# A change to a kernel

A Trainium2 kernel in Tile. Each change is traced through the code before it is run; then its result is given, and at the end why.

## The inputs

From the reference program:

~~~python
D_MODEL = 2048
BATCH = 1
SEQ = 512
DEPTH = 1
CTX_LEN = 256
GRID_W = 64
N_DIR = 2
MIX_WIDTH = D_MODEL
GLA_HEADS = 4
GLA_WIDTH = MIX_WIDTH // 2
GLA_DV = GLA_WIDTH // GLA_HEADS
GLA_DK = GLA_DV // 2
GLA_LR = 16
GLA_NORMALIZER = 16.0
MLSTM_HEADS = 4
MLSTM_WIDTH = MIX_WIDTH - GLA_WIDTH
MLSTM_DV = MLSTM_WIDTH // MLSTM_HEADS
MLSTM_DK = MLSTM_DV // 2
CHUNK = 64
D_FF = 128 * ((8 * D_MODEL // 3 + 127) // 128)
CONV_K = 3
EPS = 1e-6
PROJ_SIZES = (GLA_HEADS * GLA_DK, GLA_HEADS * GLA_DK, GLA_WIDTH, GLA_WIDTH, GLA_LR,
              MLSTM_HEADS * MLSTM_DK, MLSTM_HEADS * MLSTM_DK, MLSTM_WIDTH, MLSTM_WIDTH,
              N_DIR * 2 * MLSTM_HEADS)
PROJ_WIDTH = sum(PROJ_SIZES)
PROJ_SPLITS = tuple(int(s) for s in np.cumsum(PROJ_SIZES)[:-1])
kernel_name = 'hymba_gla_mlstm_convffn_prefix_block'
_drawn_inputs = setup_inputs
def setup_inputs(seed: int = 0) -> dict:
    key = jax.random.key(seed)
    ks = jax.random.split(key, 20)
    f32 = jnp.float32
    L = DEPTH
    def nrm(k, shape, s):
        return jax.random.normal(k, shape, f32) * s
    gate_base = jnp.array([0.0, 3.0], f32)[None, None, :, None]
    return {
        'x': nrm(ks[0], (BATCH, SEQ, D_MODEL), 1.0),
        'c': nrm(ks[1], (BATCH, D_MODEL), 1.0),
        'ctx': nrm(ks[2], (BATCH, CTX_LEN, D_MODEL), 1.0),
        'c_ctx': nrm(ks[3], (D_MODEL,), 1.0),
        'w_mod': nrm(ks[4], (L, D_MODEL, 6 * D_MODEL), D_MODEL ** -0.5),
        'b_mod': nrm(ks[5], (L, 6 * D_MODEL), 0.01),
        'g_norm1': 1.0 + nrm(ks[6], (L, D_MODEL), 0.05),
        'g_norm2': 1.0 + nrm(ks[7], (L, D_MODEL), 0.05),
        'w_in': nrm(ks[8], (L, D_MODEL, PROJ_WIDTH), D_MODEL ** -0.5),
        'gla_w_lr': nrm(ks[9], (L, N_DIR, GLA_LR, GLA_HEADS * GLA_DK), GLA_LR ** -0.5),
        'gla_b_lr': nrm(ks[10], (L, N_DIR, GLA_HEADS * GLA_DK), 0.1),
        'mlstm_b_gate': gate_base + nrm(ks[11], (L, N_DIR, 2, MLSTM_HEADS), 0.1),
        'gla_g_norm': 1.0 + nrm(ks[12], (L, GLA_DV), 0.05),
        'mlstm_g_norm': 1.0 + nrm(ks[13], (L, MLSTM_DV), 0.05),
        'w_out': nrm(ks[14], (L, MIX_WIDTH, D_MODEL), MIX_WIDTH ** -0.5),
        'w_up': nrm(ks[15], (L, D_MODEL, 2 * D_FF), D_MODEL ** -0.5),
        'conv_w': nrm(ks[16], (L, CONV_K, CONV_K, D_FF), 1.0 / CONV_K),
        'conv_b': nrm(ks[17], (L, D_FF), 0.01),
        'w_down': nrm(ks[18], (L, D_FF, D_MODEL), D_FF ** -0.5),
        'g_final': 1.0 + nrm(ks[19], (D_MODEL,), 0.05),
    }
def setup_inputs(seed=0):
    import zlib
    import numpy as np
    out = dict(_drawn_inputs(seed))
    spreads = {}
    factors = {'b_mod': 2.802,
     'gla_b_lr': 2.848,
     'gla_g_norm': 3.113,
     'mlstm_g_norm': 4.485,
     'conv_b': 21.515}
    for name, (base, spread) in spreads.items():
        noise = np.random.default_rng([zlib.crc32(name.encode()), seed]).standard_normal(out[name].shape)
        drawn = base * np.exp(spread * noise) if base else spread * noise
        out[name] = __import__('jax').numpy.asarray(drawn.astype(out[name].dtype))
    for name, factor in factors.items():
        out[name] = (out[name] * factor).astype(out[name].dtype)
    return out
~~~

## The kernel

This version passes the check below. Parts that the changes do not touch are left out, as marked.

~~~python
from contextlib import ExitStack
import numpy as np
import concourse.bacc as bacc
import concourse.bass as bass
import concourse.tile as tile
from concourse import mybir
from concourse._compat import with_exitstack
from concourse.bass_utils import run_bass_kernel_spmd
F32 = mybir.dt.float32
F32R = mybir.dt.float32r
U8 = mybir.dt.uint8
AF = mybir.ActivationFunctionType
ALU = mybir.AluOpType
PSUM = bass.MemoryType.PSUM
P = 128
HW = 256
D = 2048
KT = D // P
KP = KT // 2
T = 512
TJ = T // P
TC = 256
CJ = TC // P
H = 4
DK = 128
DV = 256
ROWS, GW = 8, 64
FF = 5504
NF = FF // P
EPS = 1e-6
SCALE = DK ** -0.5
DECAY = 1.0 / 16.0
LEVELS = [1, 2, 4, 8, 16, 32, 64]
QUADS = [3] + [4] * 10
NQ = len(QUADS)
GLA_COLS = {"q": 0, "k": 512, "v": 1024, "g": 2048, "lr": 3072}
ML_COLS = {"q": 3088, "k": 3600, "v": 4112, "g": 5136, "lr": 6160}
C_ID, C_LS, C_US, C_SEG = (P * i for i in range(4))
C_SA = C_SEG + T
C_ONE = C_SA + 96
C_LO = C_ONE + 1
C_END = C_LO + 64
def constants():
    c = np.zeros((P, C_END), np.float32)
    i = np.arange(P)
    c[:, C_ID : C_ID + P] = np.eye(P)
    c[:, C_LS : C_LS + P] = i[:, None] > i[None, :]
    c[:, C_US : C_US + P] = i[:, None] < i[None, :]
    c[:, C_SEG : C_SEG + T] = np.arange(T) % P > 0
    c[:, C_SA : C_SA + 96] = i[:, None] % 32 == np.arange(96)[None, :] % 32
    c[:, C_ONE] = 1.0
    c[64:96, C_LO] = -1.0
    c[32:64, C_LO + 1] = c[97, C_LO + 1] = -1.0
    return c
def picks():
    c = np.zeros((96, P), np.float32)
    for t in range(2):
        for d in range(2):
            for r in range(4):
                c[[16 + 8 * d + 4 * t + r, 80 + 8 * d + 4 * t + r], 36 * t + 32 * d + r] = 1.0
    c[0:36, 72:108] = np.eye(36)
    return c
def masks():
    m = np.zeros((P, len(LEVELS), P), np.float32)
    a, z = np.arange(P)[:, None], np.arange(P)[None, :]
    for n, b in enumerate(LEVELS):
        m[:, n, :] = (a // (2 * b) == z // (2 * b)) & (a // b != z // b)
    return m
@with_exitstack
def block_kernel(ctx: ExitStack, tc: tile.TileContext, a: dict, out: bass.AP):
    nc = tc.nc
    V, S, G, PE = nc.vector, nc.scalar, nc.gpsimd, nc.tensor
    def pool(stack, name, bufs=1, space=None, waits="pool"):
        if space is None:
            return stack.enter_context(tc.tile_pool(name=name, bufs=bufs, reuse_waits=waits))
        return stack.enter_context(tc.tile_pool(name=name, bufs=bufs, space=space, reuse_waits=waits))
    def sub(o, x, y):
        V.tensor_tensor(out=o, in0=x, in1=y, op=ALU.subtract)
    def mul(o, x, y):
        V.tensor_tensor(out=o, in0=x, in1=y, op=ALU.mult)
    def add(o, x, y):
        V.tensor_tensor(out=o, in0=x, in1=y, op=ALU.add)
    cast = [None]
    def split(hi, lo, x):
        cast[0] = S.copy(hi, x).ins
        return V.tensor_tensor(out=lo, in0=x, in1=hi.bitcast(F32), op=ALU.subtract).ins
    pinned = [False]
    def mm(*args, **kw):
        ins = PE.matmul(*args, **kw)
        if pinned[0]:
            tc.keep_in_program_order(ins)
    def tr(*args):
        ins = PE.transpose(*args)
        if pinned[0]:
            tc.keep_in_program_order(ins)
    def mm3(o, ah, al, bh, bl, start, stop, **kw):
        mm(o, ah, bh, start=start, stop=False, **kw)
        mm(o, ah, bl, start=False, stop=False, **kw)
        mm(o, al, bh, start=False, stop=stop, **kw)
    keep = pool(ctx, "keep")
    cst = keep.tile([P, C_END], F32, name="cst")
    cols = keep.tile([P, 148], F32, name="cols")
    msk = keep.tile([P, len(LEVELS), P], U8, name="msk")
    mtot = keep.tile([P, 128], F32, name="mtot")
    eps = keep.tile([P, 128], F32, name="eps")[:, 0:1]
    modc = {n: keep.tile([P, KT], F32, name=f"mod{n}") for n in (2, 3, 4, 5)}
# ... lines 107 to 120 left out
    banks8 = []
    def cc(off, n=P, p=P):
        return cst[0:p, off : off + n]
    ident = cc(C_ID)
# ... lines 125 to 127 left out
    def acc(name, shape=(P, T)):
        return (banks8[0] if banks8 else psA).tile(list(shape), F32, name=name, tag="acc")
    def psb(name, shape=(P, T)):
        return banks8[0].tile(list(shape), F32, name=name, tag="acc") if banks8 else \
            psB.tile(list(shape), F32, name=name, tag="psb")
    def ytile(k, name, shape=(P, T), dtype=F32):
        return yp.tile(list(shape), dtype, name=name, tag=f"y{k}")
    def acttile(k, part, name):
        return actp.tile([P, T], F32R, name=name, tag=f"a{part}{k}")
    def mean_rsqrt(s, n, v, t, o):
        S.activation(t, s, AF.Ln, scale=1.0 / n, bias=eps[0 : s.shape[0], :])
        V.tensor_scalar(out=v, in0=s, scalar1=1.0 / n, scalar2=EPS, op0=ALU.mult, op1=ALU.add)
        S.activation(o, t, AF.Exp, scale=-0.5)
        V.scalar_tensor_tensor(out=t, in0=o, scalar=-0.5, in1=o, op0=ALU.mult, op1=ALU.mult)
        mul(t, t, v)
        V.scalar_tensor_tensor(out=o, in0=t, scalar=1.5, in1=o, op0=ALU.add, op1=ALU.mult)
# ... lines 144 to 146 left out
    def fill():
        credit[0] += rate[0]
        while credit[0] >= 1:
            credit[0] -= 1
            if fillers:
                fillers.pop(0)()
    def load_raw(src, name, n=2, w=512):
        raw = wts[0].tile([P, n, w], F32, name=f"raw_{name}", tag="raw")
        nc.sync.dma_start(raw, src)
        return raw
    def split_new(x, name, shape, at=1):
        hi = wts[at].tile([P, *shape], F32R, name=f"hi_{name}", tag=f"hi{at}")
        lo = wts[at + 1].tile([P, *shape], F32R, name=f"lo_{name}", tag=f"lo{at}")
        parted[0] = split(hi, lo, x)
        return hi, lo
    def load_split(src, name, n=2, w=512):
        raw = load_raw(src, name, n, w)
        with tc.high_priority():
            parts = split_new(raw, name, (n, w))
        fill()
        return parts
    def behind(queue):
        stack = ExitStack()
        for ins in queue:
            stack.enter_context(tc.issue_after(ins))
        return stack
    def load_sums(src, name, queue=()):
        x = load_raw(src, name).rearrange("p a (b c) -> p (a b) c", c=HW)
        s = wts[5].tile([P, 4, HW], F32, name=f"sum_{name}", tag="sum")
        with tc.high_priority(), behind(queue):
            plain = split_new(x[:, 0:3, :], f"a{name}", (3, HW), 3)
            add(s[:, 0:2, :], x[:, 0:3:2, :], x[:, 3:4, :].to_broadcast([P, 2, HW]))
            add(s[:, 2, :], s[:, 1, :], x[:, 0, :])
            add(s[:, 3, :], s[:, 2, :], x[:, 1, :])
            sums = split_new(s, f"b{name}", (4, HW))
        return plain, sums
    def unit_steps(src, name, xh, xl, accs, late=False, rates=None):
# ... lines 184 to 200 left out
    def unit(src, name, xh, xl, n=4, late=False, rates=None):
        accs = [acc(f"{name}_{i}") for i in range(n)]
        for _ in unit_steps(src, name, xh, xl, accs, late, rates):
            pass
        return accs
    def weave(stages, steps):
        debt = 0.0
        for need in stages:
            debt += need
            while debt > 0:
                took = next(steps, None)
                if took is None:
                    debt = 0.0
                    break
                debt -= took
    def mod_load(region, n):
        raws = []
        for q in range(4):
            raws.append((wraw if q == 3 else mraw).tile([P, 4, 256], F32, name=f"raw_m{region}_{n}_{q}", tag="raw"))
            nc.sync.dma_start(raws[q], a["w_mod1"][8 * region + n, q])
        return raws
    def mod_rows(region, n, raws):
        bank = psb(f"ps_m{region}_{n}")
        ps = bank[:, 0:256]
        for q in range(4):
            for g in range(4):
                mm(ps[32 * g : 32 * g + 32, :], cact[:, 4 * q + g, :], raws[q][:, g, :],
                   start=(q == 0), stop=(q == 3), skip_group_check=True)
        rows = tmp.tile([P, 256], F32, name=f"rows_m{region}_{n}", tag="rows")
        with tc.high_priority():
            S.copy(rows, ps)
        return bank, rows
# ... lines 233 to 245 left out
    def mod_tile(name):
        if mod_raw:
            return mod_raw[-1].tile([P, 2, T], F32, name=name, tag="raw")
        mod_turn[0] ^= 1
        return wtile(name, ("sc", "qi")[mod_turn[0]], 2, T)
    def mod_chunk(region, k, i):
        name = f"m{region}_{k}_{i}"
        raw = mod_tile(f"raw_{name}")
        nc.sync.dma_start(raw, a["w_mod2"][i, region - 2, k])
        x = raw.rearrange("p a b -> p (a b)")
        at = 2 * (KT * (region - 2) + k) + i
        with tc.issue_after(parted[0]):
            V.scalar_tensor_tensor(out=x, in0=x, scalar=1.0, in1=crow[0], op0=ALU.mult, op1=ALU.mult,
                                   accum_out=mtot[:, at : at + 1])
    def mod_end(region):
        o = modc[region]
        m = mtot[:, 2 * KT * (region - 2) : 2 * KT * (region - 1)].rearrange("p (k i) -> p k i", i=2)
        add(o, m[:, :, 0], m[:, :, 1])
        add(o, o, bmod[:, 16 * region : 16 * region + 16])
        if region == 4:
            V.scalar_tensor_tensor(out=o, in0=o, scalar=1.0, in1=gn2, op0=ALU.add, op1=ALU.mult)
    def mod_row(i):
        crow[0] = accp.tile([P, KP * P], F32, name=f"crow{i}", tag="sums")
        nc.gpsimd.dma_start(crow[0], bass.AP(crow_d.tensor, crow_d.offset + KP * P * i, [[0, P], [1, KP * P]]))
    def mod_fillers(regions):
        fillers.append(lambda: mod_row(0))
        for i in range(2):
            for region in regions:
                fillers.extend(lambda r=region, k=k, i=i: mod_chunk(r, k, i) for k in range(KT))
                if i:
                    fillers.append(lambda r=region: mod_end(r))
            if i == 0:
                fillers.extend([lambda: mod_row(1)] + [lambda: None] * 4)
    def project_chunk(kp, wh, wl, o, g, first=0, last=KT - 1):
        ks = list(enumerate((2 * kp, 2 * kp + 1)))
        if g < 2:
# ... lines 282 to 294 left out
    BANKS = [(P, T)] * 2 + [(P, 2, DV)] * 2 + [(P, DK + DV)] * 2
    def project_steps(h, banks):
        for kp in range(KP):
            rate[0] = 1.25 if h > H else 0
            wh, wl = load_split(a["w_heads"][h, kp], f"h{h}_{kp}")
            for g in range(6):
                project_chunk(kp, wh, wl, banks[g], g)
                yield (1.36, 1.36, 1.44, 1.44, 1.04, 1.04)[g]
    def early_group(kp, g, w, sums):
        ps = psb(f"a1_{kp}_{g}", BANKS[g])
        project_chunk(kp, *w, ps, g, 2 * kp, 2 * kp + 1)
        o = old = sums[g]
        if g < 4 and kp in (0, EARLY):
            pl, tag = (actp, f"ah{KT - 4 + g}") if kp == 0 else (yp, f"y{4 + g}")
            o = sums[g] = pl.tile(list(BANKS[g]), F32, name=f"e{kp}_{g}", tag=tag)
# ... lines 310 to 315 left out
    def early_pair(w, sums):
        (wh, wl), ps = w, [psb(f"a1_0_{g}", BANKS[g]) for g in range(2)]
        for n, (ws, xs) in enumerate(((wh, hx[0]), (wl, hx[0]), (wh, hx[1]))):
            for k in range(2):
                for g in range(2):
                    mm(ps[g], ws[:, k, P * g : P * g + P], xs[k], start=(n == 0 and k == 0), stop=(n == 2 and k == 1))
        for g in range(2):
            sums[g] = actp.tile(list(BANKS[g]), F32, name=f"e0_{g}", tag=f"ah{KT - 4 + g}")
            with tc.high_priority():
                S.activation(sums[g], ps[g], AF.Copy, scale=SCALE if g == 0 else 1.0)
    early_both = []
    def project_first():
        banks = [acc(f"a0_{g}", BANKS[g]) for g in range(6)]
        both = accp.tile([P, CJ, T], F32, name="e0_c", tag="sums")
        early_both.append(both)
        sums = [None] * 4 + [both[:, j, 0 : DK + DV] for j in range(CJ)]
# ... lines 332 to 340 left out
        for _ in range(8):
# ... lines 342 to 395 left out
    glr = states.tile([98, T + TC], F32R, name="glr")
    acol = states.tile([P, 2, CJ + TJ, H], F32, name="acol")
    thr = states.tile([P, 2, TJ, H], F32, name="thr")
    gcol = states.tile([P, 2, TJ, H], F32, name="gcol")
    wc = states.tile([P, 2, CJ + 2 * TJ - 2, H], F32, name="wc")
    pick = states.tile([96, 128], F32R, name="pick")
    negg = [states.tile([36, T], F32R, name=f"neg{p}") for p in "hl"]
    bg = states.tile([36, 24], F32, name="bg")[:, 0:2]
    accp = pool(st_h, "accp")
    dram = ctx.enter_context(tc.tile_pool(name="dram", bufs=1, space=bass.MemoryType.DRAM))
    crow_d = dram.tile([KT, P], F32, name="crow_d", tag="crow")
# ... lines 407 to 410 left out
    EARLY = 4
# ... lines 412 to 415 left out
    wsm = xp.tile([P, KT, 32], F32, name="wsm")
    cact = xp.tile([P, KT, 32], F32, name="cact")
    cv = xp.tile([P, 32], F32, name="cv")
    ce = xp.tile([P, 32], F32, name="ce")
    bp1 = xp.tile([P, KT], F32, name="bp1")
    scol = xp.tile([P, KT, 2], F32, name="scol")
    shcol = xp.tile([P, KT, 2], F32, name="shcol")
    rstd = xp.tile([P, T + TC], F32, name="rstd")
# ... lines 424 to 427 left out
    xcp = [actp.tile([P, 2, TC], F32, name=f"xc{j}", tag=f"al{KT // 2 + j}") for j in range(KT // 2)]
# ... lines 429 to 439 left out
    def stream_rstd(xs, o, name, n):
        tot = xp.tile([P, T], F32, name=f"sq_{name}", tag="sqs")
        for k, x in enumerate(xs):
            sq = tot if k == 0 else tmp.tile([P, T], F32, name=f"sq_{name}{k}", tag="sq")
# ... lines 444 to 446 left out
        ps = psb(f"ss_{name}", (P, n))
        for i in range(0, T, n):
            mm(ps, ones, tot[:, i : i + n], start=(i == 0), stop=(i + n == T))
        var = tmp.tile([P, n], F32, name=f"var_{name}", tag="sq")
        scr = tmp.tile([P, n], F32, name=f"scr_{name}", tag="sq")
        mean_rsqrt(ps, D, var, scr, o)
    rl, rc = rstd[:, 0:T], rstd[:, T:]
    def modulate(n, streams):
# ... lines 455 to 459 left out
        for k in (2 * n, 2 * n + 1):
# ... lines 461 to 466 left out
            if "c" in streams:
                V.tensor_scalar(out=xc[k], in0=xc[k], scalar1=scol[:, k, 1:2],
                                scalar2=shcol[:, k, 1:2], op0=ALU.mult, op1=ALU.add)
                hc[0].append(hcp.tile([P, TC], F32R, name=f"hch{k}"))
                hc[1].append(hcp.tile([P, TC], F32R, name=f"hcl{k}"))
# ... lines 472 to 479 left out
    cr = [tmp.tile([KT, P], F32, name=f"cr{i}", tag="rows") for i in range(2)]
# ... lines 481 to 487 left out
    mskf = mraw.tile([P, len(LEVELS), P], F32, name="mskf", tag="raw")
# ... lines 489 to 491 left out
    pickf = mraw.tile([96, 128], F32, name="pickf", tag="raw")
# ... lines 493 to 495 left out
    def small_rows(i):
        c0, n = ((0, T), (T, TC))[i]
        ps = psb(f"glr{c0}", (96, n))
        mm(ps, cc(C_SA, 96), gm[i], start=True, stop=True)
        o = glr[0:96, c0 : c0 + n]
        with tc.high_priority():
            S.copy(o, ps)
            V.scalar_tensor_tensor(out=o, in0=o.bitcast(F32), scalar=cc(C_LO, 1, 96), in1=ps, op0=ALU.mult, op1=ALU.add)
    pinned[0] = True
    for c0, n, hs, m in ((0, T, hx, gm[0]), (T, TC, hc, gm[1])):
        ps = psb(f"gm{c0}", (P, n))
# ... lines 507 to 523 left out
    def wtile(name, tag, *shape):
        return (wkh if tag in ("qk", "v", "kn", "vn") else wk).tile([P, *shape], F32, name=name, tag=tag)
# ... lines 526 to 545 left out
    def log_sigmoid(o, ps, t):
        S.activation(t, ps, AF.Abs)
        S.activation(t, t, AF.Exp, scale=-1.0)
        S.activation(t, t, AF.Ln, bias=1.0)
        V.scalar_tensor_tensor(out=o, in0=ps, scalar=0.0, in1=t, op0=ALU.min, op1=ALU.subtract)
    def finish(h, ob, ssq, yT):
        var = wtile(f"var{h}", "st1", TJ)
        scr = wtile(f"scr{h}", "st2", TJ)
# ... lines 554 to 564 left out
    def gla_prep(h, out):
# ... lines 566 to 568 left out
        wlr = wk.tile([98, 2, DK], F32R, name=f"wlr{h}", tag="wlr")
# ... lines 570 to 598 left out
        ps = psb(f"cdec{h}", (P, CJ, 2, DK))
# ... lines 600 to 603 left out
        ps = psb(f"csum{h}", (P, 2, CJ, DK))
# ... lines 605 to 617 left out
    def crossed(ex, b, fwd):
        n = T // (2 * b)
        at, step = (b, T - b) if fwd else (0, T + b)
        return bass.AP(ex.tensor, ex.offset + at, [ex.ap[0], [2 * b, n], [step, 2], [1, b]])
    def level_decays(h, lv, bt):
        b = LEVELS[lv]
        n = T // (2 * b)
        ex = wk2.tile([P, 2, T], F32, name=f"ex{h}_{lv}", tag="ex")
# ... lines 626 to 634 left out
    def gla_ahead(h, prep):
        prep["ex"] = [level_decays(h, lv, prep["bt"]) for lv in range(2)]
    def gla(h, pair, qk, v, kn, vn, yT, prep, fill, after, pending, first=iter(())):
# ... lines 638 to 643 left out
        ps = psb(f"sd{h}", (P, TJ))
# ... lines 645 to 726 left out
    def ml_gates(end):
        W = T + TC
        rows = [slice(32 * d, 32 * d + H) for d in range(2)]
        lat0, ctx0 = (TC, 0), (0, T)
        li = wk2.tile([36, W], F32, name="li", tag="ex")
        pf = wk2.tile([36, W], F32, name="pf", tag="ex")
        ab = wk.tile([36, W], F32, name="ab", tag="tmp")
        cum = wk.tile([36, W], F32, name="cum", tag="la")
# ... lines 735 to 762 left out
        dg = wk.tile([36, TJ, H], F32, name="dg", tag="st1")
# ... lines 764 to 793 left out
    def mlstm(h, _, qk, v, kn, vn, yT):
# ... lines 795 to 804 left out
        for d in range(2):
# ... lines 806 to 810 left out
            ed = wk2.tile([P, 10 * P + 6], F32, name=f"ed{h}{d}", tag="ex")
# ... lines 812 to 819 left out
            G.affine_select(out=e, in_=e, compare_op=ALU.is_ge, fill=0.0, base=0,
                            pattern=[[0, TJ], [s, P]], channel_multiplier=-s)
            pd.append((e, ed[:, T:].rearrange("p (a b) -> p a b", b=DV + 2)))
        yield 4.2
        ps = psb(f"ktt{h}", (P, TJ, P))
        for i in range(TJ):
            tr(ps[:, i, :], k[:, P * i : P * i + P], ident)
        ktt = [ytile(14, f"ktt{h}0", (P, TJ - 1, P)), wtile(f"ktt{h}1", "cla", TJ - 1, P)]
        for d in range(2):
            V.tensor_tensor(out=ktt[d], in0=ps[:, d : d + 3, :],
                            in1=wc[:, d, CJ : CJ + 3, hh : hh + 1].to_broadcast([P, TJ - 1, P]), op=ALU.mult)
        yield 2.7
        c0 = wtile(f"c0{h}", "state", 2, DV + 2)
        st = [[c0[:, d, :]] + [pd[d][1][:, n, :] for n in range(TJ - 1)] for d in range(2)]
        for d in range(2):
            ps = psb(f"cst{h}{d}", (P, DV + 2))
            for j in range(CJ):
                mm(ps, kt[:, d, j, :], vn[j], start=(j == 0), stop=(j == CJ - 1))
            S.copy(c0[:, d, :], ps)
        yield 1.4
        ps = psb(f"s{h}", (P, TJ, P))
        for i in range(TJ):
            js = slice(P * i, P * i + P)
            mm(ps[:, i, :], k[:, js], q[:, js], start=True, stop=True)
        for d in range(2):
            mul(pd[d][0], pd[d][0], ps)
        yield 1.4
        for n in range(TJ - 1):
            for d, i in ((0, n), (1, 2 - n)):
                ps = psb(f"st{h}{d}{n}", (P, DV + 2))
                mm(ps, ktt[d][:, i, :], v[i + d], start=True, stop=True)
                V.scalar_tensor_tensor(out=st[d][n + 1], in0=st[d][n], scalar=wc[:, d, CJ + 3 + n, hh : hh + 1],
                                       in1=ps, op0=ALU.mult, op1=ALU.add)
# ... lines 853 to 856 left out
        for j in range(TJ):
            for d in range(2):
                po = psb(f"po{h}_{j}{d}", (P, DV + 2))
                js = slice(P * j, P * j + P)
                mm(po, qs[:, d, js], st[d][TJ - 1 - j if d else j], start=True, stop=False)
                mm(po, pd[d][0][:, j, :], v[j], start=False, stop=True)
                dn = wtile(f"dn{h}_{j}{d}", f"dn{d}", 1)
                V.tensor_scalar(out=dn, in0=po[:, DV : DV + 1], scalar1=-1.0, scalar2=thr[:, d, j, hh : hh + 1],
# ... lines 865 to 877 left out
    mod_fillers((2, 3, 4, 5))
    pinned[0] = True
    preps = [{} for _ in range(H)]
    def first_stages(tiles):
        prep = gla_prep(0, preps[0])
        next(prep)
        yield 1
        next(prep)
        yield 1.4
        small_rows(1)
        yield 1.4
        next(prep)
        yield 2.8
        gla_ahead(0, preps[0])
# ... lines 892 to 897 left out
        gla_ahead(2, preps[2])
        ends.append(end)
    ends = []
    def stages(h, tiles):
        yield 2.7
        if h >= H:
            yield from mlstm(h, *tiles, yT)
        elif h + 1 < H:
            end = yield from gla(h, *tiles, yT, preps[h], (4.1, 2), gla_prep(h + 1, preps[h + 1]), ends.pop())
            gla_ahead(h + 1, preps[h + 1])
            ends.append(end)
        else:
            end = yield from gla(h, *tiles, yT, preps[h], (2.7, 1.3), iter(()), ends.pop())
            yield from ml_gates(end)
    tiles = evict(0, first)
    for h in range(1, 2 * H):
        if h + 1 < 2 * H:
            accs = [acc(f"a{h + 1}_{g}", BANKS[g]) for g in range(6)]
            steps = project_steps(h + 1, accs)
        else:
            rate[0] = 1.5
            accs = [acc(f"ga0_{i}") for i in range(4)]
            steps = unit_steps(a["w_gates"][0], "ga0", *hx, accs)
        weave(first_stages(tiles) if h == 1 else stages(h, tiles), steps)
        for _ in steps:
# ... lines 923 to 930 left out
    rp = pool(st_3, "rp")
    mod_raw.append(pool(st_3, "mraw3", 4, waits="tile"))
    rate[0] = 1.75
    for g in range(4):
        if g:
            accs = unit(a["w_gates"][g], f"ga{g}", *hx)
        for i in range(4):
            k = 4 * g + i
            sg = gp.tile([P, T], F32, name=f"sg{k}", tag="sg")
            with tc.high_priority():
                S.activation(sg, accs[i], AF.Silu if g < 2 else AF.Sigmoid)
                mul(yT[k], yT[k], sg)
    tc.keep_in_program_order(S.preload_act_table_set("natural_log_exp_and_others"))
    yh, yl, x2 = [], [], []
    for k in range(KT):
        yh.append(acttile(k, "h", f"yTh{k}"))
        yl.append(acttile(k, "l", f"yTl{k}"))
        split(yh[k], yl[k], yT[k])
    def residual(k, ps, gate, sl=slice(0, T)):
        xx = x2[k][:, sl]
        V.scalar_tensor_tensor(out=xx, in0=ps, scalar=gate[:, k : k + 1], in1=xx, op0=ALU.mult, op1=ALU.add)
    def square(k, sums, pl, tag, sl=slice(0, T)):
        n = sl.stop - sl.start
        first = not sums
        sq = pl.tile([P, n], F32, name=f"sq{tag}{k}", tag=f"{tag}s" if first else f"{tag}{k}" if k >= KT - 2 else tag)
        S.activation(sq, x2[k][:, sl], AF.Square)
        if first or k >= KT - 2:
            sums.append(sq)
        else:
            add(sums[0], sums[0], sq)
    def idle_products(o, x, n):
        for _ in range(n):
            mm(o, ones, x, start=True, stop=True)
    def token_rstd(sums, pl, name, n=T, idle=0):
        nj = n // P
        ps = psb(f"ps_{name}", (P, nj))
        for i, sq in enumerate(sums):
            for j in range(nj):
                mm(ps[:, j : j + 1], sq[:, P * j : P * j + P], cst[:, C_ONE : C_ONE + 1],
                   start=(i == 0 and j == 0), stop=(i == len(sums) - 1), skip_group_check=True)
        var, scr, r = (pl.tile([P, nj], F32, name=f"{t}_{name}", tag=t) for t in ("rs1", "rs2", "rs3"))
        with tc.high_priority():
            mean_rsqrt(ps, D, var, scr, r)
        yield
        o = psb(f"rb_{name}", (P, n))
        idle_products(o[:, 0:P], sums[0][:, 0:P], idle)
        for j in range(nj):
            mm(o[:, P * j : P * j + P], r[:, j : j + 1].to_broadcast([P, P]), ident, start=True, stop=True)
        yield o
    x2d = [dram.tile([P, T], F32, name=f"x2d{k}", tag=f"x{k}") for k in range(KT)]
    sums2 = []
    for n in range(4):
        pinned[0] = n == 3
        accs = unit(a["w_out"][n], f"wo{n}", yh, yl)
        for k in range(4 * n, 4 * n + 4):
            x2.append(ytile(k, f"x2_{k}"))
            nc.sync.dma_start(x2[k], a["xT"][k])
        with tc.high_priority():
            for i in range(4):
                residual(4 * n + i, accs[i], modc[2])
                nc.gpsimd.dma_start(x2d[4 * n + i], x2[4 * n + i])
                square(4 * n + i, sums2, rp, "sq")
    with tc.high_priority():
        _, r2 = token_rstd(sums2, rp, "rms2", idle=4)
        idle_products(acc("idle", (P, P)), sums2[0][:, 0:P], 7)
    pinned[0] = False
    assert not fillers
# ... lines 998 to 1005 left out
    def operand(j, part, what, name, shape, dtype=F32R):
        return bp.tile(list(shape), dtype, name=name, tag=f"b{part}{what}{j}")
    def flat(x):
        return x.rearrange("p a b -> p (a b)")
    bq = [[operand(j, part, "q", f"bq{part}{j}", (P, 4, HW)) for j in range(KP)] for part in "hl"]
    bt = [[operand(j, part, "t", f"bt{part}{j}", (P, 3, HW)) for j in range(KP)] for part in "hl"]
    h2 = [[flat(b[k // 2][:, 2 * (k % 2) : 2 * (k % 2) + 2, :]) for k in range(KT)] for b in bq]
    with tc.high_priority():
        for k in range(KT):
            sk, bk = modc[4][:, k : k + 1], modc[3][:, k : k + 1]
            V.scalar_tensor_tensor(out=x2[k], in0=x2[k], scalar=sk, in1=r2, op0=ALU.mult, op1=ALU.mult)
            S.activation(h2[0][k], x2[k], AF.Identity, bias=bk)
            V.scalar_tensor_tensor(out=h2[1][k], in0=x2[k], scalar=bk, in1=h2[0][k].bitcast(F32), op0=ALU.add,
                                   op1=ALU.subtract)
    def half(k, i):
        return x2[k][:, HW * i : HW * i + HW]
    def rest(j):
        return half(4 * (j // 2) + 2, j % 2)
    def token_sums(j):
        k0, k1 = 2 * j, 2 * j + 1
        for k in (k0, k1):
            S.activation(x2[k], x2[k], AF.Identity, bias=modc[3][:, k : k + 1])
        sub(half(k0, 0), half(k0, 1), half(k0, 0))
        sub(half(k0, 1), half(k0, 1), half(k1, 1))
        sub(half(k1, 1), half(k1, 1), half(k0, 0))
        split(flat(bt[0][j][:, 0:2, :]), flat(bt[1][j][:, 0:2, :]), x2[k0])
        sub(rest(j), half(k1, 1), half(k1, 0))
        split(bt[0][j][:, 2, :], bt[1][j][:, 2, :], half(k1, 1))
    def token_last(j):
        split(bq[0][j][:, 1, :], bq[1][j][:, 1, :], rest(j))
    cwt = fp.tile([P, NF, 9], F32, name="cwt")
    cbt = fp.tile([P, 152], F32, name="cbt")[:, 0:NF]
    nc.sync.dma_start(cwt, a["conv_w"])
    nc.sync.dma_start(cbt, a["conv_b"])
    pads = fp.tile([P, 4, ROWS + 2, GW + 2], F32, name="pads")
    G.memset(pads, 0.0)
    gs = {}
    PRODUCTS = ((0, 0, bq, 0), (0, 1, bq, 2), (0, 2, bq, 1), (1, 2, bt, 2), (1, 0, bt, 1), (1, 1, bt, 0), (1, 3, bq, 3))
    def seven(src, name, queue=()):
        ps = [acc(f"{name}_{n}", (P, 2, HW)) for n in range(7)]
        for kp in range(KP):
            w = load_sums(src[kp], f"{name}_{kp}", queue if kp < 3 else ())
            for o, (g, s, b, c) in zip(ps, PRODUCTS):
                for m in range(2):
                    ms = slice(P * m, P * m + P)
                    mm3(o[:, m, :], w[g][0][:, s, ms], w[g][1][:, s, ms], b[0][kp][:, c, :], b[1][kp][:, c, :],
                        kp == 0 and m == 0, kp == KP - 1, skip_group_check=True)
        return ps
    def four(ps, name, put):
        p1, p2, p4, p6, p7, p5, p3 = ps
        u, v = ytile(9, f"u_{name}", (P, 2, HW)), ytile(11, f"v_{name}", (P, 2, HW))
        with tc.high_priority():
            S.copy(u, p1)
            put(0, 0, u, p2, ALU.add)
            sub(u, u, p6)
            sub(v, p7, u)
            put(1, 0, v, p4, ALU.subtract)
            put(1, 1, v, p5, ALU.add)
            sub(u, u, p5)
            put(0, 1, u, p3, ALU.add)
    def first_f(q):
        return 4 * q - 1 if q else 0
    def up_gate(q):
        if q == 0:
            accs = unit(a["w_up3"][0], "ug0", *h2, n=3, late=True)
            with tc.high_priority():
                for i, ps in enumerate(accs):
                    S.copy(pads[:, i, 1 : ROWS + 1, 1 : GW + 1], ps.rearrange("p (r c) -> p r c", c=GW))
        else:
            def put(mh, th, x, ps, op):
                V.tensor_tensor(out=pads[:, 2 * mh : 2 * mh + 2, 1 + 4 * th : 5 + 4 * th, 1 : GW + 1],
                                in0=x.rearrange("p m (r c) -> p m r c", c=GW),
                                in1=ps.rearrange("p m (r c) -> p m r c", c=GW), op=op)
            four(seven(a["w_up4"][2 * q - 2], f"ug{q}"), f"ug{q}", put)
    def convolve(q):
        convs = []
        for i in range(QUADS[q]):
# ... lines 1083 to 1092 left out
            S.activation(t, t, AF.Silu)
            convs.append(t)
        return convs
    def product(q, convs, i):
        if q == 0:
            gh, gl = (ytile((4, 5, 7, 15, 2, 6)[2 * i + n], f"g{p}{i}", dtype=F32R) for n, p in enumerate("hl"))
        elif q == NQ - 1:
            gh, gl = (operand(4 + i, p, "t", f"g{p}{first_f(q) + i}", (P, T)) for p in "hl")
        else:
            gh, gl = (ytile(2 * i + n, f"g{p}{first_f(q) + i}", dtype=F32R) for n, p in enumerate("hl"))
        split(gh, gl, convs[i])
        gs[first_f(q) + i] = (gh, gl)
    def up_val(q, convs, queue):
        def put(mh, th, x, ps, op):
            t = ytile(13, f"t{q}_{mh}{th}", (P, 2, HW))
            V.tensor_tensor(out=t, in0=x, in1=ps, op=op)
            for i in range(2):
                c = convs[2 * mh + i][:, HW * th : HW * th + HW]
                mul(c, c, t[:, i, :])
            if (mh, th) in ((1, 1), (0, 1)):
                for i in range(2):
                    product(q, convs, 2 * mh + i)
        four(seven(a["w_up4"][2 * q - 1], f"uv{q}", queue), f"uv{q}", put)
    def down_block(q, blk, by_f=False):
        accs = [acc(f"dn{q}_{blk}_{i}") for i in range(4)]
        fs = list(range(first_f(q), first_f(q) + QUADS[q]))
        for p in range(0, len(fs), 2):
            pair = fs[p : p + 2]
            wh, wl = load_split(a["w_down"][blk][:, pair[0] : pair[0] + len(pair), :], f"d{pair[0]}_{blk}", n=len(pair))
            order = [(i, ff) for i in range(4) for ff in range(len(pair))]
            if by_f:
                order = [(i, ff) for ff in range(len(pair)) for i in range(4)]
            for i, ff in order:
                f = pair[ff]
                mm3(accs[i], wh[:, ff, P * i : P * i + P], wl[:, ff, P * i : P * i + P],
                    gs[f][0], gs[f][1], f == fs[0], f == fs[-1])
        return accs
    def down_sums(q, blks, by_f=False):
        for blk in blks:
            accs = down_block(q, blk, by_f and blk == blks[0])
            with tc.high_priority():
                for i in range(4):
                    k = 4 * blk + i
                    name = f"st{q}_{k}"
                    t = ytile(15 if q else 0, name) if i == 3 else stp.tile([P, T], F32, name=name, tag="st")
                    S.activation(t, accs[i], AF.Copy, scale=modc[5][:, k : k + 1])
                    nc.gpsimd.dma_start(x2d[k], t, accum_op=ALU.add)
    up_gate(0)
    st_p.close()
    banks8.append(pool(ctx, "psM", 8, PSUM, waits="tile"))
    for j in reversed(range(KP)):
        token_sums(j)
    vals = []
    accs = [acc(f"uv0_{i}") for i in range(3)][::-1]
    for _ in unit_steps(a["w_up3"][1], "uv0", *h2, accs):
        pass
    for i, ps in enumerate(accs):
        vals.append(ytile((0, 1, 3)[i], f"uv0s{i}"))
        with tc.high_priority():
            S.copy(vals[i], ps)
    for j in range(KP):
# ... lines 1154 to 1162 left out
        up_val(q, convolve(q), queue)
    down_sums(NQ - 2, (3,))
    tc.keep_in_program_order(S.preload_act_table_set("natural_log_exp_and_others"))
    q = NQ - 1
    fs = list(range(first_f(q), NF))
    xf = [operand(j, "h", "q", f"xf{j}", (P, 2, T), F32) for j in range(KP)]
    x2 = [xf[k // 2][:, k % 2, :] for k in range(KT)]
    for k in range(12):
        nc.gpsimd.dma_start(x2[k], x2d[k])
    halves = [slice(0, T // 2), slice(T // 2, T)]
    class Late:
        at = {}
        def tile(self, shape, dtype, name, tag):
            n = self.at.setdefault(tag, len(self.at))
            return ytile((n + 8) % 16, name, shape, dtype)
    sqp = Late()
    sums3 = [[], []]
    for blk in range(3):
        accs = down_block(q, blk)
        with tc.high_priority():
            for i in range(4):
                residual(4 * blk + i, accs[i], modc[5])
        for k in range(4 * blk, 4 * blk + 4):
            for hf, sl in enumerate(halves):
                square(k, sums3[hf], sqp, f"fq{hf}", sl)
            S.activation(x2[k], x2[k], AF.Copy, scale=gnf[:, k : k + 1])
        if blk == 0:
            for k in range(12, KT):
                nc.gpsimd.dma_start(x2[k], x2d[k])
    wd = []
    for n, f in enumerate(fs):
        raw = wts[0].tile([P, T], F32, name=f"raw_dl{f}", tag="raw")
        wh, wl = (operand(n, part, "t", f"dl{part}{f}", (P, T)) for part in "hl")
        nc.sync.dma_start(raw, a["w_down"][3][:, f, :])
        with tc.high_priority():
            split(wh, wl, raw)
        wd.append((wh, wl))
    def scaled(hf, sl, r3):
        r3s = sqp.tile([P, T // 2], F32, name=f"r3s{hf}", tag=f"r3s{hf}")
        S.copy(r3s, r3)
        for k in range(0, KT, 2):
            o = operand(k // 2, "l", "q", f"o{hf}_{k}", (P, 2, T // 2), F32)
            for i in range(2):
                xx = x2[k + i][:, sl]
                if k + i >= 12:
                    V.scalar_tensor_tensor(out=o[:, i, :], in0=xx, scalar=gnf[:, k + i : k + i + 1], in1=r3,
                                           op0=ALU.mult, op1=ALU.mult)
                elif k in (2, 6) or k + i == 10:
                    G.tensor_tensor(out=o[:, i, :], in0=xx, in1=r3s, op=ALU.mult)
                else:
                    mul(o[:, i, :], xx, r3)
            eng = nc.scalar if hf and k % 4 == 2 else nc.sync
            eng.dma_start(out[k : k + 2, :, sl].rearrange("k p t -> p k t"), o)
    pinned[0] = True
    root = None
    for hf, sl in enumerate(halves):
        accs = [acc(f"dl{hf}_{i}", (P, T // 2)) for i in range(4)]
        order = [(n, i) for n in range(len(fs)) for i in range(4)]
        if hf == 1:
            order = [(n, i) for i in range(4) for n in range(len(fs))]
        for at, (n, i) in enumerate(order):
            if hf and at in (4, 8):
                with tc.high_priority():
                    r3 = next(root)
                    if at == 8:
                        scaled(0, halves[0], r3)
            gh, gl = gs[fs[n]]
            mm3(accs[i], wd[n][0][:, P * i : P * i + P], wd[n][1][:, P * i : P * i + P],
                gh[:, sl], gl[:, sl], n == 0, n == len(fs) - 1)
        with tc.high_priority():
            for i in range(4):
                residual(12 + i, accs[i], modc[5], sl)
                square(12 + i, sums3[hf], sqp, f"fq{hf}", sl)
        root = token_rstd(sums3[hf], sqp, f"rmsf{hf}", T // 2, idle=4 * hf)
    with tc.high_priority():
        _, r3 = root
        scaled(1, halves[1], r3)
    pinned[0] = False
def arrange(x, c, ctx, c_ctx, w_mod, b_mod, g_norm1, g_norm2, w_in, gla_w_lr, gla_b_lr, mlstm_b_gate,
            gla_g_norm, mlstm_g_norm, w_out, w_up, conv_w, conv_b, w_down, g_final):
    def col(v):
        return v.reshape(-1, P).T
    def blocks(w, n):
        return w.reshape(-1, 2, P, n).transpose(0, 2, 1, 3)
    w_in, w_out, w_up, w_down = w_in[0], w_out[0], w_up[0], w_down[0]
    r = {}
    r["consts"] = constants()
    r["masks"] = masks()
    r["picks"] = picks()
    r["cols"] = np.concatenate([col(g_norm1[0]), col(g_norm2[0]), col(b_mod[0]), col(g_final), col(gla_g_norm[0]),
                                col(mlstm_g_norm[0])], 1)
    r["c_row"] = c[0].reshape(KT, P)
    r["cvec"] = np.concatenate([col(c[0]), col(c_ctx)], 1)
    r["xT"] = x[0].T.reshape(KT, P, T)
    r["ctxT"] = ctx[0].T.reshape(KT // 2, 2, P, TC).transpose(0, 2, 1, 3)
    r["w_mod1"] = w_mod[0][:, : 2 * D].reshape(4, 4, P, 16, 256).transpose(3, 0, 2, 1, 4)
    r["w_mod2"] = w_mod[0][:, 2 * D :].T.reshape(4, KT, P, 2, 2, T).transpose(3, 0, 1, 2, 4, 5)
    small = np.concatenate([w_in[:, GLA_COLS["lr"] : GLA_COLS["lr"] + 16], w_in[:, ML_COLS["lr"] : ML_COLS["lr"] + 16]], 1)
    r["w_small"] = small.reshape(KT, P, 32).transpose(1, 0, 2)
    heads = []
    for cols in (GLA_COLS, ML_COLS):
        for h in range(H):
            w = np.concatenate([w_in[:, cols[n] + s * h : cols[n] + s * h + s]
                                for n, s in (("q", DK), ("k", DK), ("v", DV))], 1)
            heads.append(blocks(w, 512))
    r["w_heads"] = np.stack(heads)
    gates = np.concatenate([w_in[:, cols["g"] : cols["g"] + 1024] for cols in (GLA_COLS, ML_COLS)], 1)
    r["w_gates"] = np.stack([blocks(gates[:, 512 * g : 512 * g + 512], 512) for g in range(4)])
    lr = np.zeros((2, 98, H * DK), np.float32)
    for row in range(0, 96, 32):
        lr[:, row : row + 16] = gla_w_lr[0]
    lr[:, 96:] = gla_b_lr[0][:, None, :]
    r["w_lr"] = lr.reshape(2, 98, H, DK).transpose(2, 1, 0, 3)
    bg = np.zeros((36, 2), np.float32)
    for d in range(2):
        bg[32 * d : 32 * d + H] = mlstm_b_gate[0, d].T
    r["b_gate"] = bg
    r["w_out"] = np.stack([blocks(w_out[:, 512 * n : 512 * n + 512], 512) for n in range(4)])
    up = np.stack([blocks(w_up[:, FF * s + 384 + 512 * q : FF * s + 896 + 512 * q], 512)
                   for q in range(10) for s in range(2)])
    r["w_up4"] = up.reshape(20, KP, P, 4, HW)[:, :, :, [0, 2, 3, 1], :].reshape(up.shape)
    r["w_up3"] = np.stack([blocks(w_up[:, FF * s : FF * s + 384], 384) for s in range(2)])
    r["w_down"] = w_down.reshape(NF, P, 4, 512).transpose(2, 1, 0, 3)
    r["conv_w"] = conv_w[0].reshape(9, NF, P).transpose(2, 1, 0)
    r["conv_b"] = col(conv_b[0])
    return {k: np.ascontiguousarray(v) for k, v in r.items()}
def build(nc, arrays):
    ins = {k: nc.dram_tensor(f"in_{k}", v.shape, mybir.dt.from_np(v.dtype), kind="ExternalInput").ap()
           for k, v in arrays.items()}
    out = nc.dram_tensor("out_0", (KT, P, T), F32, kind="ExternalOutput").ap()
    with tile.TileContext(nc) as tc:
        block_kernel(tc, ins, out)
def kernel(**inputs):
    arrays = arrange(**{k: np.asarray(v) for k, v in inputs.items()})
    nc = bacc.Bacc("TRN2", target_bir_lowering=False, num_devices=1, dynamic_dma_scratch_size=1024)
    build(nc, arrays)
    r = run_bass_kernel_spmd(nc, [{f"in_{k}": v for k, v in arrays.items()}], core_ids=[0])
    return r.results[0]["out_0"].reshape(D, T).T.reshape(1, T, D)
~~~

## The check

Each version is built for the chip and then run in the instruction-level simulator with its race detector on. The run must end, and the outputs must be finite and agree with the reference within bounds. A version can fail by a data race, a semaphore race, a deadlock, NaN or inf, wrong values, a read of memory that it has not written, or a refusal by the build. The simulator fills memory that was never written with NaN and refuses most reads of bytes that still belong to an earlier tile. Tile gives a tile its slot at its first write; tiles of one tag take their slots in the order in which the code first writes them, while other ready work may be reordered; a deadlock over slots is found when the kernel is built.

## Change 1, to the kernel above

~~~diff
--- before.py
+++ after.py
@@ -961,21 +961,22 @@
     def idle_products(o, x, n):
         for _ in range(n):
             mm(o, ones, x, start=True, stop=True)
-    def token_rstd(sums, pl, name, n=T, idle=0):
-        nj = n // P
-        ps = psb(f"ps_{name}", (P, nj))
+    def token_rstd(sums, pl, name, sl=slice(0, T), idle=0):
+        n = sl.stop - sl.start
+        cuts = [min(c, n - P) for c in range(0, n, P)]
+        ps = psb(f"ps_{name}", (P, len(cuts)))
         for i, sq in enumerate(sums):
-            for j in range(nj):
-                mm(ps[:, j : j + 1], sq[:, P * j : P * j + P], cst[:, C_ONE : C_ONE + 1],
+            for j, c in enumerate(cuts):
+                mm(ps[:, j : j + 1], sq[:, c : c + P], cst[:, C_ONE : C_ONE + 1],
                    start=(i == 0 and j == 0), stop=(i == len(sums) - 1), skip_group_check=True)
-        var, scr, r = (pl.tile([P, nj], F32, name=f"{t}_{name}", tag=t) for t in ("rs1", "rs2", "rs3"))
+        var, scr, r = (pl.tile([P, len(cuts)], F32, name=f"{t}_{name}", tag=t) for t in ("rs1", "rs2", "rs3"))
         with tc.high_priority():
             mean_rsqrt(ps, D, var, scr, r)
         yield
         o = psb(f"rb_{name}", (P, n))
         idle_products(o[:, 0:P], sums[0][:, 0:P], idle)
-        for j in range(nj):
-            mm(o[:, P * j : P * j + P], r[:, j : j + 1].to_broadcast([P, P]), ident, start=True, stop=True)
+        for j, c in enumerate(cuts):
+            mm(o[:, c : c + P], r[:, j : j + 1].to_broadcast([P, P]), ident, start=True, stop=True)
         yield o
     x2d = [dram.tile([P, T], F32, name=f"x2d{k}", tag=f"x{k}") for k in range(KT)]
     sums2 = []
@@ -1169,7 +1170,7 @@
     x2 = [xf[k // 2][:, k % 2, :] for k in range(KT)]
     for k in range(12):
         nc.gpsimd.dma_start(x2[k], x2d[k])
-    halves = [slice(0, T // 2), slice(T // 2, T)]
+    parts = [slice(0, 320), slice(320, T)]
     class Late:
         at = {}
         def tile(self, shape, dtype, name, tag):
@@ -1177,37 +1178,43 @@
             return ytile((n + 8) % 16, name, shape, dtype)
     sqp = Late()
     sums3 = [[], []]
-    for blk in range(3):
+    def squares(k):
+        for hf, sl in enumerate(parts):
+            square(k, sums3[hf], sqp, f"fq{hf}", sl)
+    for blk in range(2):
         accs = down_block(q, blk)
         with tc.high_priority():
             for i in range(4):
                 residual(4 * blk + i, accs[i], modc[5])
         for k in range(4 * blk, 4 * blk + 4):
-            for hf, sl in enumerate(halves):
-                square(k, sums3[hf], sqp, f"fq{hf}", sl)
+            squares(k)
             S.activation(x2[k], x2[k], AF.Copy, scale=gnf[:, k : k + 1])
         if blk == 0:
             for k in range(12, KT):
                 nc.gpsimd.dma_start(x2[k], x2d[k])
-    wd = []
+    wd = [[], []]
+    for n in range(0, len(fs), 2):
+        wh, wl = load_split(a["w_down"][2][:, fs[n] : fs[n] + 2, :], f"d{fs[n]}_2")
+        wd[0].extend((wh[:, i], wl[:, i]) for i in range(2))
     for n, f in enumerate(fs):
         raw = wts[0].tile([P, T], F32, name=f"raw_dl{f}", tag="raw")
         wh, wl = (operand(n, part, "t", f"dl{part}{f}", (P, T)) for part in "hl")
         nc.sync.dma_start(raw, a["w_down"][3][:, f, :])
         with tc.high_priority():
             split(wh, wl, raw)
-        wd.append((wh, wl))
+        wd[1].append((wh, wl))
     def scaled(hf, sl, r3):
-        r3s = sqp.tile([P, T // 2], F32, name=f"r3s{hf}", tag=f"r3s{hf}")
+        n = sl.stop - sl.start
+        r3s = sqp.tile([P, n], F32, name=f"r3s{hf}", tag=f"r3s{hf}")
         S.copy(r3s, r3)
         for k in range(0, KT, 2):
-            o = operand(k // 2, "l", "q", f"o{hf}_{k}", (P, 2, T // 2), F32)
+            o = operand(k // 2, "l", "q", f"o{hf}_{k}", (P, 2, n), F32)
             for i in range(2):
                 xx = x2[k + i][:, sl]
-                if k + i >= 12:
+                if k + i >= 8:
                     V.scalar_tensor_tensor(out=o[:, i, :], in0=xx, scalar=gnf[:, k + i : k + i + 1], in1=r3,
                                            op0=ALU.mult, op1=ALU.mult)
-                elif k in (2, 6) or k + i == 10:
+                elif k in (2, 6):
                     G.tensor_tensor(out=o[:, i, :], in0=xx, in1=r3s, op=ALU.mult)
                 else:
                     mul(o[:, i, :], xx, r3)
@@ -1215,28 +1222,30 @@
             eng.dma_start(out[k : k + 2, :, sl].rearrange("k p t -> p k t"), o)
     pinned[0] = True
     root = None
-    for hf, sl in enumerate(halves):
-        accs = [acc(f"dl{hf}_{i}", (P, T // 2)) for i in range(4)]
-        order = [(n, i) for n in range(len(fs)) for i in range(4)]
-        if hf == 1:
-            order = [(n, i) for i in range(4) for n in range(len(fs))]
-        for at, (n, i) in enumerate(order):
-            if hf and at in (4, 8):
-                with tc.high_priority():
-                    r3 = next(root)
-                    if at == 8:
-                        scaled(0, halves[0], r3)
-            gh, gl = gs[fs[n]]
-            mm3(accs[i], wd[n][0][:, P * i : P * i + P], wd[n][1][:, P * i : P * i + P],
-                gh[:, sl], gl[:, sl], n == 0, n == len(fs) - 1)
-        with tc.high_priority():
-            for i in range(4):
-                residual(12 + i, accs[i], modc[5], sl)
-                square(12 + i, sums3[hf], sqp, f"fq{hf}", sl)
-        root = token_rstd(sums3[hf], sqp, f"rmsf{hf}", T // 2, idle=4 * hf)
+    for hf, sl in enumerate(parts):
+        for b, blk in enumerate((2, 3)):
+            accs = [acc(f"dl{hf}{blk}_{i}", (P, sl.stop - sl.start)) for i in range(4)]
+            order = [(n, i) for n in range(len(fs)) for i in range(4)]
+            if hf and b:
+                order = [(n, i) for i in range(4) for n in range(len(fs))]
+            for at, (n, i) in enumerate(order):
+                if hf and b == 0 and at in (5, 14):
+                    with tc.high_priority():
+                        r3 = next(root)
+                        if at == 14:
+                            scaled(0, parts[0], r3)
+                gh, gl = gs[fs[n]]
+                wh, wl = wd[b][n]
+                mm3(accs[i], wh[:, P * i : P * i + P], wl[:, P * i : P * i + P],
+                    gh[:, sl], gl[:, sl], n == 0, n == len(fs) - 1)
+            with tc.high_priority():
+                for i in range(4):
+                    residual(4 * blk + i, accs[i], modc[5], sl)
+                    square(4 * blk + i, sums3[hf], sqp, f"fq{hf}", sl)
+        root = token_rstd(sums3[hf], sqp, f"rmsf{hf}", sl, idle=4 * hf)
     with tc.high_priority():
         _, r3 = root
-        scaled(1, halves[1], r3)
+        scaled(1, parts[1], r3)
     pinned[0] = False
 def arrange(x, c, ctx, c_ctx, w_mod, b_mod, g_norm1, g_norm2, w_in, gla_w_lr, gla_b_lr, mlstm_b_gate,
             gla_g_norm, mlstm_g_norm, w_out, w_up, conv_w, conv_b, w_down, g_final):
~~~

### Trace

1. The hunks, in order.
 - `token_rstd`: takes a slice `sl`. The `nj` column blocks become `cuts`, which may overlap. It touches `ps_*`, `rb_*` and tags rs1 to rs3.
 - `halves` becomes `parts` = 0:320 and 320:512.
 - The block loop runs over 2 blocks instead of 3, and `squares(k)` wraps the two square calls.
 - `wd` becomes two lists. `wd[0]` holds two `load_split` pairs of `w_down[2]` (tags raw, hi1, lo1). `wd[1]` holds the old operand tiles.
 - `scaled`: widths become n, the `gnf` multiply starts at k = 8, and the GpSimd case 10 goes.
 - The last loop runs blocks 2 and 3 for each part, with `next(root)` at 5 and 14 of (part 1, block 2).

2. `cuts` for each call. For rms2, n = 512 gives [0, 128, 256, 384], the old blocks. For part 0, n = 320 gives min(0,192), min(128,192), min(256,192) = [0, 128, 192]. For part 1, n = 192 gives [0, 64]. The union covers 0:320 and 0:192. The largest ends are 192+128 = 320 and 64+128 = 192, so no slice leaves its tile.

3. Do overlapping cuts double anything? In `ps`, column j sums `sq[:, c : c + P]` on its own, so tokens 192 to 255 appear in columns 1 and 2 with equal meaning. In `rb`, `o[:, c : c + P]` is written with `start=True, stop=True`. Columns 192:256 are overwritten, not added, and get r of the same tokens. The Trainium skill's PSUM page says a starting matmul clears bits and not data, so columns 0:192 keep their values. Both writes are on TensorE, whose matmuls that page puts in program order.

4. The `ps` group starts only at i = 0, j = 0. Columns 1 and 2 then find clear bits and overwrite at i = 0. At i = 1 and 2 (squares 14 and 15) they add. The mean is over D, as before.

5. Coverage of blocks. Output tiles 0 to 7 get `residual` in the shortened loop. Tiles 8 to 11 get it by `residual(4 * blk + i, accs[i], modc[5], sl)` with blk = 2, and tiles 12 to 15 with blk = 3, once per part. Who fills `x2[8..11]` first? `for k in range(12)` loads them from `x2d`, and 12 to 15 load at blk == 0. All are written before any residual reads them.

6. The final gain. For k = 0 to 7 the `AF.Copy` with `gnf` follows the squares. For 8 to 11 that Copy no longer runs, and `if k + i >= 8` multiplies by `gnf` in `scaled`. Each tile gets the gain exactly once. The GpSimd branch keeps k = 2 and 6 (tiles 2, 3, 6, 7), with both inputs in SBUF since `r3s` is a copy, so the bar on GpSimd touching PSUM is kept.

7. Squares. Each part's list starts with the k = 0 tile. Tiles 1 to 7 add in the loop, then 8 to 13 add and 14, 15 are appended, giving 3 entries. Widths are 320 and 192, matching the sum tiles.

8. `Late` slots. Order of first tags: fq0s y8, fq1s y9, fq0 y10, fq1 y11, fq014 y12, fq015 y13, rs1 y14, rs2 y15, rs3 y0, r3s0 y1, fq114 y2, fq115 y3, r3s1 y4. Is a gated value still in y0 to y7? The products of q = 9 are there, last read by `down_sums(NQ - 2, (3,))`, which comes earlier. Those of q = 10 are `operand(4 + i, p, "t", ...)`. No live tile shares a slot. Width 320 is 1280 bytes, within 2048.

9. Weights. `fs` is 39 to 42, so the slices are 39:41 and 41:43, and NF = 43 admits both. `load_split` gives [P, 2, 512] tiles. `wh[:, i]` is [P, 512], and `wh[:, P * i : P * i + P]` is a 128-column stationary operand. `extend` consumes its generator at once, so wh and wl are bound correctly. In the final loop `wd[b][n]` pairs b = 0 with block 2 and b = 1 with block 3.

10. Could hi1/lo1 deadlock? Both pairs must live together into part 1, block 2, so each tag needs two buffers. No later `load_split` follows; the four `raw_dl` tiles take only tag raw, and their parts go to `operand(n, part, "t")` with n = 0 to 3, apart from the gated values at 4 to 7. The buffer counts of `wts` stand on left-out lines. With one buffer the second pair would wait for ever; no printed line shows that count, so this stays a doubt and not a finding.

11. PSUM turns in the 8-buffer `acc` tag. A (part 0, block 2) takes 4 and B (part 0, block 3) takes 4. C (part 1, block 2) reuses A's after the four `residual` reads. All four C tiles are first written at trips 0 to 3. At trip 5 `ps_rmsf0` needs one bank of B, freed by residuals of finished products. At 14 `rb_rmsf0` needs another. D0 and D1 fit in B's other two, and D2 and D3 follow once C or `ps` frees a bank. Each wait points to earlier work, so no cycle forms even with PE pinned. A [P, 320] tile is 1280 bytes, inside its 2 KiB bank.

12. Generator calls. Part 0 creates `root` after both blocks. Trip 5 of 16 runs to the first yield, and trip 14 returns `o`. `scaled(0, parts[0], r3)` then reads only columns 0:320, which all 16 residuals of that part have finished. Part 1's `_, r3 = root` unpacks exactly two yields. `idle_products` reads `sums[0][:, 0:P]`, 128 of 192 columns.

13. Output. `o` is 2·320·4 = 2560 bytes in tags sized for 4096 (`bq` shape). The second part reuses the tag after the first DMA. The DMAs cover 0:320 and 320:512 of every pair, with equal source and destination shapes. The gated operands `gh[:, sl]` are 320 and 192 columns, under 512.

14. Weighing. No fault follows from the printed lines. The riskiest new access is the long hold on the two hi1/lo1 pairs. Next is the double write of columns 192:256 of `rb_rmsf0`, closed by `start=True, stop=True` with equal values. The forecast is that the version will pass, with the unseen `wts` depth as the remaining risk.

Verdict before the run: it passes the check (chance of passing: 86 in 100).

### Result

The version passed the check.

## Why change 1 passed

A near version read memory that it had not written, or went out of bounds:

~~~text
RuntimeError: Attempt to read data for psum tensor ps_rmsf0_23252 (id: 666) accessed memory that's potentially conflicting with
  - dl03_0_23167 (line 129, id: 658)
~~~

From that version to this one:

~~~diff
--- before.py
+++ after.py
@@ -964,9 +964,9 @@
     def token_rstd(sums, pl, name, sl=slice(0, T), idle=0):
         n = sl.stop - sl.start
-        cuts = [(c, min(P, n - c)) for c in range(0, n, P)]
+        cuts = [min(c, n - P) for c in range(0, n, P)]
         ps = psb(f"ps_{name}", (P, len(cuts)))
         for i, sq in enumerate(sums):
-            for j, (c, w) in enumerate(cuts):
-                mm(ps[0:w, j : j + 1], sq[:, c : c + w], cst[:, C_ONE : C_ONE + 1],
+            for j, c in enumerate(cuts):
+                mm(ps[:, j : j + 1], sq[:, c : c + P], cst[:, C_ONE : C_ONE + 1],
                    start=(i == 0 and j == 0), stop=(i == len(sums) - 1), skip_group_check=True)
         var, scr, r = (pl.tile([P, len(cuts)], F32, name=f"{t}_{name}", tag=t) for t in ("rs1", "rs2", "rs3"))
@@ -976,6 +976,6 @@
         o = psb(f"rb_{name}", (P, n))
         idle_products(o[:, 0:P], sums[0][:, 0:P], idle)
-        for j, (c, w) in enumerate(cuts):
-            mm(o[:, c : c + w], r[0:w, j : j + 1].to_broadcast([w, P]), cc(C_ID, w, w), start=True, stop=True)
+        for j, c in enumerate(cuts):
+            mm(o[:, c : c + P], r[:, j : j + 1].to_broadcast([P, P]), ident, start=True, stop=True)
         yield o
     x2d = [dram.tile([P, T], F32, name=f"x2d{k}", tag=f"x{k}") for k in range(KT)]
~~~

The place most easily broken is the norm of a part whose width is no multiple of 128. `parts` has widths 320 and 192, and `mean_rsqrt(ps, D, var, scr, r)` reads every row and column of `ps` (`S.activation(t, s, AF.Ln, ...)`, `V.tensor_scalar(out=v, in0=s, ...)`). `cuts = [min(c, n - P) ...]` keeps that read covered: the starts are 0, 128, 192 and 0, 64, and each product writes `ps[:, j : j + 1]`, all 128 rows.

The near version cut 320 into widths 128, 128 and 64 and wrote `ps[0:w, j : j + 1]`. Rows 64 to 127 of column 2 got no value in this tile, though the read took them. Its message names a read of `ps_rmsf0` against `dl03_0`, the first accumulator of part 0, block 3, whose bank it reused. Which of the two reads stopped is not named; likely the first. The rule that bytes of an earlier tile may not be read comes from the check's description and the message.

The price is that tokens 192 to 255, and in part 1 tokens 384 to 447, are summed twice, in separate columns, and columns 192:256 of `rb_rmsf0` and 64:128 of `rb_rmsf1` are written twice. Both writes use `start=True`, so the second replaces equal values. The PSUM page of the Trainium skill states that such a matmul overwrites.

On a chip. No chip run of this version is shown, and a pass in the simulator leaves that open.

The trace in hindsight. The forecast was right. Steps 2 and 3 decided it: they recount the cuts and show that the overlap replaces and does not add. The trace missed one link: it never said that `mean_rsqrt` reads all rows of `ps`, nor that the full 128-row cuts are what fills them, so the place where the near version failed was passed over, and step 14 ranked the two hi1/lo1 pairs first. Step 10 rested on left-out lines for the depth of `wts`; the pass settles that the build found no deadlock there. Step 11's account of banks is supported by the near message, where `ps_rmsf0` meets a tile of part 0, block 3.

To carry over. When a split becomes uneven, check that every row and column a later whole-tile read takes is still written; if the last piece is shifted back to full size instead, check that the overlap is overwritten and not accumulated.
